# Hybrid block: gated delta rule, S5 scan, output projection, Winograd-form feed-forward

A Trainium2 kernel in Tile, and a series of changes to it. Each change is traced through the code, then its result is given.

The kernel normalizes prompt and sample tokens, runs a convolution, a gated delta rule per head and an S5 state-space branch, and spills intermediates to DRAM tiles such as `scr_o` and `scr_z`. The float32 products of the output projection and the feed-forward are made on TensorE from high and low `F32R` halves in three matmuls by `mm3`, with weights streamed through `unit`. In `w_out`, `block` accumulates in PSUM banks of tag "m" while a `hook` interleaves other work; `firsts`, `turn` and `scaled` then normalize `acc` tiles and transpose them through banks of tag "x" into `vals`. `step` combines the `vals` blocks in place into the Winograd operands `T1` to `T4`, and `put` splits all but `T4` into pairs, most of them in buffers of tag "slot". Semaphores are generated from the recorded tile accesses, and the `bufs` of each tag bound how many of its tiles are live.

## The inputs

The reference program's inputs, by name, type and shape:

~~~text
x_prompt: float32 [1, 512, 2048]
x_sample: float32 [8, 16, 2048]
state_conv_qkv: float32 [1, 8, 3, 3072]
state_delta: float32 [1, 8, 8, 128, 128]
state_s5_re: float32 [1, 8, 64, 64]
state_s5_im: float32 [1, 8, 64, 64]
meta_tokens: float32 [16, 2048]
ln_in_g: float32 [2048]
ln_in_b: float32 [2048]
w_in: float32 [1, 2048, 5136]
conv_w: float32 [1, 4, 3072]
dn_a_log: float32 [1, 8]
dn_dt_bias: float32 [1, 8]
dn_norm_w: float32 [1, 128]
s5_a_re: float32 [1, 64, 64]
s5_a_im: float32 [1, 64, 64]
s5_log_dt: float32 [1, 64]
s5_b_re: float32 [1, 64, 64, 16]
s5_b_im: float32 [1, 64, 64, 16]
s5_c_re: float32 [1, 64, 16, 64]
s5_c_im: float32 [1, 64, 16, 64]
s5_d: float32 [1, 1024]
s5_w_glu: float32 [1, 1024, 1024]
s5_b_glu: float32 [1, 1024]
w_out: float32 [1, 2048, 2048]
ln1_g: float32 [1, 2048]
ln1_b: float32 [1, 2048]
ffn_w_gate: float32 [1, 2048, 5632]
ffn_w_up: float32 [1, 2048, 5632]
ffn_w_down: float32 [1, 5632, 2048]
ln2_g: float32 [1, 2048]
ln2_b: float32 [1, 2048]
~~~

## The kernel

This version passes the check below. Parts that the changes do not touch are left out, as marked.

~~~python
import math
from contextlib import ExitStack
import numpy as np
import concourse.bass as bass
import concourse.tile as tile
from concourse import mybir
F32 = mybir.dt.float32
F32R = mybir.dt.float32r
I32 = mybir.dt.int32
AF = mybir.ActivationFunctionType
ALU = mybir.AluOpType
PSUM = bass.MemoryType.PSUM
DRAM = bass.MemoryType.DRAM
P = 128
D = 2048
KT = D // P
NMETA, NPR, NSB, NSL = 16, 512, 8, 16
TP = NMETA + NPR
T = TP + NSB * NSL
TO = T - NMETA
H = 8
QKV = 3072
COL_Z, COL_A, COL_U = 3072, 4096, 4112
FH = 5632
NG, NP_, NH = 64, 64, 16
LN_EPS, RMS_EPS = 1e-5, 1e-6
ALPHA = 2.0 ** 0.25
MAGIC = 12582912.0
UNITS = [(0, 112), (112, 112), (224, 112), (336, 96), (432, 96), (528, 128)]
SU = 5
XPW = 3 + TP + NSB * 19
YCW = XPW - 3
EXT = 1 + TP // 4 + NSB * 5
NCH = TO // 4
SPLIT = (256, 384)
HT = TO // 2
ROUNDS = [(0, 4), (4, 4), (8, 4), (12, 4), (16, 4)]
LAST = [(0, 448), (448, 192)]
XCOLS = [[(0, 0, 128)], [(0, 128, 128)], [(0, 256, 64), (64, 576, 64)], [(0, 320, 128)], [(0, 448, 128)]]
BLK = 129 * P
GROUPS = [(0, 3, 112), (3, 5, 96), (5, 6, 128)]
TWO_PI = 2.0 * math.pi
CONST = {}
def _consts():
# ... lines 45 to 60 left out
    parts["cidx"] = np.tile(cidx[None, :], (P, 1))
# ... lines 62 to 67 left out
CONSTS = _consts()
def bc(ap, shape):
    return ap.to_broadcast(shape)
class Builder:
    def __init__(self, tc, io, stop=None):
        self.tc, self.nc, self.io, self.stop = tc, tc.nc, io, stop
        self.units = []
        self.issued = []
        self.quads = []
        self.raws = []
    def rsqrt(self, pool, x, shape, tag):
        v = self.nc.vector
        y = pool.tile([P] + shape[1:], I32, name=f"{tag}_y", tag=f"{tag}_y")
        t = pool.tile([P] + shape[1:], F32, name=f"{tag}_t", tag=f"{tag}_t")
        n = shape[0]
        yi, tt = y[:n], t[:n]
        yf = yi.bitcast(F32)
        v.tensor_scalar(yi, x.bitcast(I32), -0.5, float(0x5F3759DF), op0=ALU.mult, op1=ALU.add)
        for _ in range(3):
            v.scalar_tensor_tensor(tt, yf, -0.5, yf, op0=ALU.mult, op1=ALU.mult)
            v.tensor_tensor(tt, tt, x, op=ALU.mult)
            v.scalar_tensor_tensor(yf, tt, 1.5, yf, op0=ALU.add, op1=ALU.mult)
        return yf
    def exp(self, pool, out, x, shape, tag):
# ... lines 92 to 94 left out
        nn = pool.tile(full, F32, name=f"{tag}_n", tag=f"{tag}_n")[:n]
        r = pool.tile(full, F32, name=f"{tag}_r", tag=f"{tag}_r")[:n]
        q = pool.tile(full, F32, name=f"{tag}_q", tag=f"{tag}_q")[:n]
        ei = pool.tile(full, I32, name=f"{tag}_e", tag=f"{tag}_e")[:n]
# ... lines 99 to 109 left out
    def push(self, src, kn, n):
        def make():
            raw = self.wp.tile([P, 1024], F32, name="raw", tag="raw", bufs=2)[:, : kn * n]
            self.nc.sync.dma_start(raw.rearrange("p (k n) -> p k n", n=n), src)
            return self.halves(raw, n)
        self.units.append(make)
    def halves(self, val, n):
        nc = self.nc
        w = val.shape[1]
        hi = self.wp.tile([P, 1024], F32R, name="whi", tag="whi", bufs=3)[:, :w]
        lo = self.wp.tile([P, 1024], F32R, name="wlo", tag="wlo", bufs=3)[:, :w]
        nc.scalar.activation(hi, val, AF.Copy)
        nc.vector.tensor_sub(lo, val, hi.bitcast(F32))
        return hi.rearrange("p (k n) -> p k n", n=n), lo.rearrange("p (k n) -> p k n", n=n)
    def unit(self, ahead=2):
        while self.units and len(self.issued) < 1 + ahead:
            self.issued.append(self.units.pop(0)())
        return self.issued.pop(0)
    def push_quad(self, blocks, kn, n):
# ... lines 129 to 133 left out
        def raw(nm):
            i = at + names.index(nm)
            self.load_quads(i)
            return self.raws[i]
        def total(key, x, y, op):
            o = self.wp.tile([P, 1024], F32, name="raw", tag="raw", bufs=2)[:, : kn * n]
            self.nc.vector.tensor_tensor(o, x, y, op=op)
            st[key] = o
            return o
# ... lines 143 to 155 left out
    def load_quads(self, upto):
        while len(self.raws) <= min(upto, len(self.quads) - 1):
            src, kn, n = self.quads[len(self.raws)]
            r = self.rawp.tile([P, 1024], F32, name="rq", tag="rq", bufs=self.nrq)[:, : kn * n]
            self.nc.sync.dma_start(r.rearrange("p (k n) -> p k n", n=n), src)
            self.raws.append(r)
    def ln_stats(self, pool, st, n, tag):
        v = self.nc.vector
        mv = pool.tile([P, 2], F32, name=f"{tag}_mv", tag=f"{tag}_mv")
        v.bn_aggr(mv[:n], st[:n])
        ve = pool.tile([P, 1], F32, name=f"{tag}_ve", tag=f"{tag}_ve")
        v.tensor_scalar(ve[:n], mv[:n, 1:2], LN_EPS, None, op0=ALU.add)
        rs = self.rsqrt(pool, ve[:n], [n, 1], tag)
        return mv[:n, 0:1], rs
    def build(self):
        tc, nc, io = self.tc, self.nc, self.io
        with ExitStack() as ctx:
            self.dr = ctx.enter_context(tc.tile_pool(name="dr", bufs=1, space=DRAM))
            self.scr_u = self.dr.tile([1024, 4, EXT], F32, name="scr_u")
            self.scr_y = self.dr.tile([1024, 4, NCH], F32, name="scr_y")
            self.scr_o = self.dr.tile([1024, TO], F32, name="scr_o")
            self.scr_z = self.dr.tile([1024, TO], F32, name="scr_z")
            self.scr_kq = [self.dr.tile([P, 2, T], F32, name=f"scr_kq{h}") for h in range(H)]
            self.scr_v = [self.dr.tile([P, T], F32, name=f"scr_v{h}") for h in range(H)]
            self.scr_g = [self.dr.tile([6, BLK], F32, name=f"scr_g{i}") for i in range(2)]
            self.scr_r = [self.dr.tile([2, 6, BLK], F32, name=f"scr_r{i}") for i in range(2)]
            self.scr_x = self.dr.tile([2, 8, P, TO], F32, name="scr_x")
            self.scr_h = self.dr.tile([20, P, 7, HT], F32, name="scr_h")
            self.scr_f = self.dr.tile([8, P, HT], F32, name="scr_f")
            self.scr_t = self.dr.tile([2, P, 4, HT], F32, name="scr_t")
            self.gctx = ctx.enter_context(ExitStack())
            self.cp = ctx.enter_context(tc.tile_pool(name="cp", bufs=1, reuse_waits="tile"))
            self.par = ctx.enter_context(tc.tile_pool(name="par", bufs=1, reuse_waits="tile"))
            self.wp = ctx.enter_context(tc.tile_pool(name="wp", bufs=1, reuse_waits="tile"))
# ... lines 190 to 195 left out
    def load_consts(self):
        self.ident = self.cp.tile([P, P], F32, name="ident")
        self.nc.sync.dma_start(self.ident, self.io["consts"][:, :P])
    def late_consts(self):
        self.nc.sync.dma_start(self.consts, self.io["consts"][:, P:])
    def c(self, name, n=None, m=None):
        at, w = CONST[name]
        if name == "ident":
            return self.ident[: (n or P), : (m or P)]
        return self.consts[: (n or P), at - P : at - P + (m or w)]
    def queue_units(self):
        w = self.io["w_in"][0].rearrange("(k p) n -> p k n", p=P)
        def col(at, n):
            for u in range(2):
                self.push(w[:, 8 * u : 8 * u + 8, at : at + n], 8, n)
# ... lines 211 to 222 left out
        def out_units(n):
            for u in range(8):
                self.push(wo[:, 2 * u : 2 * u + 2, 512 * n : 512 * n + 512], 2, 512)
# ... lines 226 to 229 left out
        def half(name):
            return io_view(self.io[name][0])
# ... lines 232 to 254 left out
    def phase_a(self):
        tc, nc, io = self.tc, self.nc, self.io
        with ExitStack() as ctx:
            hp = ctx.enter_context(tc.tile_pool(name="hp", bufs=1, reuse_waits="tile"))
            self.consts = hp.tile([P, CONSTS.shape[1] - P], F32, name="consts")
            self.apar = hp
            self.h_hi = hp.tile([P, KT, T], F32R, name="h_hi")
            self.h_lo = hp.tile([P, KT, T], F32R, name="h_lo")
            self.pj = ctx.enter_context(tc.tile_pool(name="pj", bufs=2, space=PSUM, reuse_waits="tile"))
            self.sm = ctx.enter_context(tc.tile_pool(name="sm", bufs=2, space=PSUM, reuse_waits="tile"))
            with tc.tile_pool(name="s5", bufs=1, side="right", reuse_waits="tile") as self.s5p:
                with tc.tile_pool(name="boot", bufs=1, reuse_waits="tile") as bp:
                    self.boot(bp)
                with tc.tile_pool(name="boot2", bufs=1, reuse_waits="tile") as bp:
# ... lines 269 to 271 left out
                with tc.tile_pool(name="dsc", bufs=1, reuse_waits="tile") as bp:
                    self.decay_scalars(bp)
                self.cv = ctx.enter_context(tc.tile_pool(name="cv", bufs=1, reuse_waits="tile"))
                self.co = self.cv.tile([P, 24, 27], F32, name="co")
                with tc.tile_pool(name="s5w", bufs=1, side="right", reuse_waits="tile") as self.s5p:
# ... lines 277 to 281 left out
            with tc.tile_pool(name="dl", bufs=1, side="right", reuse_waits="tile") as self.dl:
# ... lines 283 to 290 left out
            self.gp = self.gctx.enter_context(tc.tile_pool(name="gelu", bufs=1, side="right", reuse_waits="tile"))
            self.gelu()
    def pst(self, stage="prep"):
        return self.sm.tile([P, 512], F32, name=f"ps_{stage}", tag=stage)
    def transpose(self, out, in_):
        k = in_.shape[0]
        self.nc.tensor.transpose(out, in_, self.c("ident", k, k))
    def boot(self, bp):
# ... lines 299 to 301 left out
        vr = bp.tile([P, P], F32, name="vr")
# ... lines 303 to 308 left out
        self.cols = par.tile([P, 41], F32, name="cols")
        a.activation(self.cols, ps[:, :41], AF.Copy)
        gcol, bcol = self.cols[:, 0:16], self.cols[:, 16:32]
        self.lnst = par.tile([P, 5, 2], F32, name="lnst")
# ... lines 313 to 315 left out
        for i, (src, c0, n) in enumerate(tiles):
            xt = bp.tile([P, D], F32, name="xt", tag="xt", bufs=3)
            nc.sync.dma_start(xt[:n], src)
            st = bp.tile([P, 4, 6], F32, name="st", tag="st", bufs=2)
# ... lines 320 to 326 left out
            val = bp.tile([P, KT, P], F32, name="val", tag="val", bufs=2)
# ... lines 328 to 338 left out
        zt = bp.tile([P, 6 * 129], F32, name="zt")
# ... lines 340 to 343 left out
        self.dnw = self.apar.tile([P, 1], F32, name="dnw")
        v.tensor_scalar(self.dnw, self.cols[:, 40:41], 0.5, None, op0=ALU.mult)
        self.bglu = par.tile([P, 8], F32, name="bglu")
        v.tensor_scalar(self.bglu, self.cols[:, 32:40], 0.5, None, op0=ALU.mult)
    def project(self, cols, evac, lo=0, n=328, m=P, ku=2):
        nc = self.nc
        ps = [self.pj.tile([P, 512], F32, name=f"pj{i}", tag="pj") for i in range(2)]
# ... lines 351 to 361 left out
    def decay_scalars(self, dl):
        nc, io, par = self.nc, self.io, self.par
        v, a = nc.vector, nc.scalar
        ab = dl.tile([16, T], F32, name="ab", tag="ab", bufs=1)
        def evac(ps):
            a.activation(ab[:, 0:328], ps[0][:16, :328], AF.Copy)
            a.activation(ab[:, 328:656], ps[1][:16, :328], AF.Copy)
        self.project(None, evac, m=16)
        row = self.apar.tile([P, 16], F32, name="abrow")
# ... lines 371 to 375 left out
        at = dl.tile([P, 6, 16], F32, name="abt", tag="abt")
        a.activation(at.rearrange("p u c -> p (u c)"), ps[:, :96], AF.Copy)
        self.beta = self.apar.tile([P, 6, 8], F32, name="beta")
        a.activation(self.beta, at[:, :, 8:16], AF.Tanh, scale=0.5)
        v.tensor_scalar(self.beta, self.beta, 0.5, 0.5, op0=ALU.mult, op1=ALU.add)
        x = dl.tile([P, 6, 8], F32, name="spx", tag="spx")
        v.tensor_tensor(x, at[:, :, 0:8], row[:, None, 0:8].to_broadcast([P, 6, 8]), op=ALU.add)
        ein = dl.tile([P, 56], F32, name="ein", tag="ein")
# ... lines 384 to 386 left out
        eo = dl.tile([P, 56], F32, name="eo", tag="eo")
        self.exp(dl, eo, ein, [P, 56], "ex1")
        e = eo[:, 0:48]
        s = dl.tile([P, 48], F32, name="lps", tag="lps")
        w = dl.tile([P, 48], F32, name="lpw", tag="lpw")
        q = dl.tile([P, 48], F32, name="lpq", tag="lpq")
# ... lines 393 to 403 left out
        self.g = self.apar.tile([P, 6, 8], F32, name="g")
# ... lines 405 to 413 left out
        gm = dl.tile([P, 8, 8], F32, name="gm", tag="gm")
        v.tensor_tensor(gm, g[:, 5, :, None].to_broadcast([P, 8, 8]), self.c("bm")[:, None, :].to_broadcast([P, 8, 8]), op=ALU.mult)
        mm(ps[:, 96:160], self.c("ones"), gm.rearrange("p h b -> p (h b)"), start=True, stop=True)
        gs = self.apar.tile([P, 160], F32, name="gs")
        a.activation(gs, ps[:, :160], AF.Copy)
        self.gc = gs[:, 0:48].rearrange("p (u h) -> p u h", h=8)
        ei = dl.tile([P, 200], F32, name="ei2", tag="ei2")
# ... lines 421 to 425 left out
        ee = self.apar.tile([P, 200], F32, name="ee")
# ... lines 427 to 431 left out
    def conv(self, m, out):
        nc, dl, io = self.nc, self.cv, self.io
        v, a, g = nc.vector, nc.scalar, nc.gpsimd
        xp = dl.tile([P, XPW], F32, name="xp", tag="xp", bufs=2)
# ... lines 436 to 438 left out
        def evac(ps):
            a.activation(xp[:, 3:331], ps[0][:, :328], AF.Copy)
            a.activation(xp[:, 331:531], ps[1][:, :200], AF.Copy)
            a.activation(smp[:, :, 3:19], ps[1][:, 200:328].rearrange("p (b c) -> p b c", c=16), AF.Copy)
# ... lines 443 to 445 left out
        yc = dl.tile([P, XPW], F32, name="yc", tag="yc", bufs=1)
# ... lines 447 to 451 left out
        dst = dl.tile([P, T], F32, name="cd", tag="cd", bufs=2)
# ... lines 453 to 458 left out
    def conv_rows(self):
        nc, io, cv = self.nc, self.io, self.cv
        for q in range(6):
# ... lines 462 to 464 left out
            ct = cv.tile([27, 512], F32, name="ct", tag="ct", bufs=2)
# ... lines 466 to 469 left out
    def qkv(self, h):
        self.conv(h, self.scr_kq[h][:, 1])
        self.conv(8 + h, self.scr_kq[h][:, 0])
        self.conv(16 + h, self.scr_v[h])
    def diag(self, flat, nb):
        return flat[0 : nb * 16 * 129].rearrange("(b x) -> b x", x=16 * 129)[:, : 16 * P].rearrange(
            "b (j i) -> b j i", i=P)[:, :, 0:16]
    def inv16(self, h, gt, rt, tt):
# ... lines 478 to 481 left out
        blk = dl.tile([nb, 16, 16], F32, name="blk", tag="blk", bufs=1)
        ti = dl.tile([nb, 2, 16, 16], F32, name="ti", tag="ti", bufs=1)
        pr = dl.tile([nb, 225], F32, name="pr", tag="pr", bufs=1)
# ... lines 485 to 510 left out
    def delta(self, h):
# ... lines 512 to 514 left out
        kq = dl.tile([P, 2, T], F32, name="kq", tag="kq", bufs=2)
        vf = dl.tile([P, T], F32, name="vf", tag="vf", bufs=2)
        nc.sync.dma_start(kq, self.scr_kq[h])
        nc.sync.dma_start(vf, self.scr_v[h])
        def per_unit(name, bufs=2):
            return dl.tile([P, 6, P], F32, name=name, tag=name, bufs=bufs)
        gt, qk, kd, vc, rt, tt = (per_unit(x) for x in ("gt", "qk", "kd", "vc", "rt", "tt"))
        def tmp(name, bufs=2):
            return dl.tile([P, P], F32, name=name, tag=name, bufs=bufs)
        ss = dl.tile([P, 2, 6], F32, name="ss", tag="ss", bufs=2)
        v.memset(ss, 1.0)
        for u, (c0, n) in enumerate(UNITS):
# ... lines 527 to 538 left out
            p3 = self.pst("prep")
            for j, src in enumerate((kq[:, 0, cs], kq[:, 1, cs], vf[:, cs])):
                self.transpose(p3[:n, j * P : (j + 1) * P], src)
            for j in range(2):
# ... lines 543 to 545 left out
        v.tensor_scalar(ss, ss, RMS_EPS, None, op0=ALU.add)
        nk = self.rsqrt(dl, ss[:, 0], [P, 6], "nrm")
        fc = dl.tile([P, 4, 6], F32, name="fc", tag="fc", bufs=2)
        s_, ink, neg, qe = fc[:, 0], fc[:, 1], fc[:, 2], fc[:, 3]
# ... lines 550 to 561 left out
        for lv in (16, 32, 64):
            for u0, u1, n in GROUPS[:2]:
                k = u1 - u0
                gm = dl.tile([P, 3, P], F32, name="gmk", tag="gmk", bufs=2)
                pp = dl.tile([P, 3, P], F32, name="pp", tag="pp", bufs=2)
                g.tensor_tensor(gm[:n, :k, :n], gt[:n, u0:u1, :n], self.c(f"lv{lv}", n, n)[:, None, :].to_broadcast([n, k, n]), op=ALU.mult)
                ps = self.pst("inv")
                for i in range(k):
                    mm(ps[:n, i * P : i * P + n], gm[:n, i, :n], tt[:n, u0 + i, :n], start=True, stop=True)
                view = lambda x: x[:n, : k * P].rearrange("p (u i) -> p u i", i=P)[:, :, :n]
                a.activation(pp[:n, :k, :n], view(ps), AF.Copy)
                ps = self.pst("inv")
# ... lines 574 to 581 left out
        sb = dl.tile([P, 8, P], F32, name="sb", tag="sb", bufs=1)
        nc.sync.dma_start(sb, io["state_delta"][0, :, h].rearrange("b d e -> d b e"))
        ms = dl.tile([P, 6], F32, name="ms", tag="ms", bufs=2)
        v.memset(ms, 1.0)
        s_prev = None
        for u, (c0, n) in enumerate(UNITS):
            cs = slice(c0, c0 + n)
            rhs = vc[:n, u]
            if u == SU:
# ... lines 591 to 594 left out
                kqs = dl.tile([P, 2, P], F32, name="kqs", tag="kqs", bufs=1)
# ... lines 596 to 608 left out
            ps = self.pst("seq")
# ... lines 610 to 612 left out
            po = self.pst("seq")
# ... lines 614 to 620 left out
            if u == SU:
                for q in range(2):
                    xm = dl.tile([P, 4, P], F32, name="xm", tag="xm", bufs=1)
# ... lines 624 to 631 left out
            else:
                ps = self.pst("seq")
                mm(ps[:, :P], kd[:n, u], x[:n], start=True, stop=True)
                s_new = dl.tile([P, P], F32, name="st", tag="st", bufs=3)
# ... lines 636 to 642 left out
        v.tensor_scalar(ms, ms, 1.0 / P, None, op0=ALU.mult)
        v.tensor_tensor(ms, ms, qe, op=ALU.add)
        f = self.rsqrt(dl, ms, [P, 6], "rms")
        of = dl.tile([P, TO], F32, name="of", tag="of", bufs=1)
        for u0, u1, n in GROUPS:
# ... lines 648 to 655 left out
    def project_z(self, h):
        nc, dl = self.nc, self.cv
        zs = dl.tile([P, TO], F32, name="zs", tag="cd", bufs=2)
        def evac(ps):
            for i in range(2):
                s = zs[:, 320 * i : 320 * i + 320]
                nc.scalar.activation(s, ps[i][:, :320], AF.Tanh, scale=0.5)
                nc.vector.scalar_tensor_tensor(s, s, 1.0, ps[i][:, :320], op0=ALU.add, op1=ALU.mult)
        self.project(None, evac, lo=NMETA, n=320)
        nc.sync.dma_start(self.scr_z[h * P : (h + 1) * P], zs)
    def s5_boot(self, bp):
        nc, io, par, sp = self.nc, self.io, self.par, self.s5p
        v, a, g = nc.vector, nc.scalar, nc.gpsimd
        cw = bp.tile([P, P], F32, name="cw")
# ... lines 670 to 672 left out
        self.cw = self.apar.tile([P, 4, 24], F32, name="cwc")
        a.activation(self.cw.rearrange("p i m -> p (i m)"), ps[:, :96], AF.Copy, scale=0.5)
        self.sc = self.apar.tile([P, 24, 24], F32, name="scT")
        for q in range(3):
            sc = bp.tile([24, 1024], F32, name="sc", tag="lrow", bufs=3)
# ... lines 678 to 683 left out
        rows = bp.tile([32, 4, P], F32, name="rows")
        nc.scalar.dma_start(rows[:, 0], io["s5_a_re"][0].rearrange(two, g=2))
        nc.scalar.dma_start(rows[:, 1], io["s5_a_im"][0].rearrange(two, g=2))
        ld = bp.tile([32, 2], F32, name="ld")
        nc.scalar.dma_start(ld, io["s5_log_dt"][0].rearrange("(t g) -> t g", g=2))
        v.tensor_copy(rows[:, 2].rearrange("t (g p) -> t g p", g=2), ld[:, :, None].to_broadcast([32, 2, 64]))
        dsrc = bp.tile([32, 32], F32, name="dsrc")
# ... lines 691 to 695 left out
        pt = sp.tile([P, 4, 32], F32, name="s5par")
# ... lines 697 to 699 left out
        def small(name, n=32):
            return bp.tile([P, n], F32, name=name)
# ... lines 702 to 710 left out
        c1 = 6.28125
        c2 = float(np.float32(TWO_PI - c1))
        c3 = float(np.float32(TWO_PI - c1 - c2))
        v.tensor_scalar(nn, th, 1.0 / TWO_PI, MAGIC, op0=ALU.mult, op1=ALU.add)
        v.tensor_scalar(nn, nn, -MAGIC, None, op0=ALU.add)
# ... lines 716 to 720 left out
        self.halfpi = self.apar.tile([P, 1], F32, name="halfpi")
# ... lines 722 to 726 left out
        self.lam = sp.tile([P, 2, 32], F32, name="lam")
# ... lines 728 to 730 left out
        self.r4 = sp.tile([P, 32], F32, name="r4")
        v.tensor_tensor(self.r4, mag, mag, op=ALU.mult)
        v.tensor_tensor(self.r4, self.r4, self.r4, op=ALU.mult)
        self.f4 = sp.tile([P, 3, 32], F32, name="f4")
# ... lines 735 to 738 left out
        fh = sp.tile([P, 32], F32R, name="fh")
# ... lines 740 to 757 left out
        bt = bp.tile([P, 2, 32, 16], F32, name="bt")
        for i, nm in enumerate(("s5_b_re", "s5_b_im")):
            bn = bp.tile([32, 2048], F32, name="bn", tag="bn", bufs=1)
# ... lines 761 to 766 left out
        self.bb = sp.tile([P, 2, 32, 16], F32, name="bb")
        x1 = bp.tile([P, 2, 32, 16], F32, name="x1b")
        x2 = bp.tile([P, 2, 32, 16], F32, name="x2b")
# ... lines 770 to 774 left out
        self.ct = sp.tile([P, 2, 32, 16], F32, name="ctm")
        for i, nm in enumerate(("s5_c_re", "s5_c_im")):
            ps = self.pst()
            for q in range(4):
                cn = bp.tile([16, 1024], F32, name="cn", tag="lrow", bufs=3)
# ... lines 780 to 783 left out
        self.x0 = sp.tile([P, 2, 8, 32], F32, name="x0")
        ps = self.pst()
        for i, nm in enumerate(("state_s5_re", "state_s5_im")):
            sv = io[nm][0].rearrange("b (t g) p -> (b t) (g p)", g=2)
            for q in range(2):
                xr = bp.tile([P, P], F32, name="xr", tag="xr", bufs=4)
# ... lines 790 to 792 left out
        self.fin = sp.tile([P, 2, 9, 32], F32, name="fin")
    def s5_work(self):
        sp, g = self.s5p, self.nc.gpsimd
        self.uf = [sp.tile([P, 4, EXT], F32, name=f"uf{i}") for i in range(2)]
        self.hz = [sp.tile([P, 2, 4, 8, 32], F32, name=f"hz{i}") for i in range(2)]
        self.bp4 = [sp.tile([P, 2, 4, 4, 32], F32, name=f"bp4{i}") for i in range(2)]
        self.dk = [sp.tile([P, 2, EXT], F32, name=f"dk{i}") for i in range(2)]
        for t in self.uf + self.hz + self.bp4 + self.dk:
            g.memset(t, 0.0)
# ... lines 802 to 805 left out
        def evac(ps):
            a.activation(uf[:, :, 1:83], ps[0][:, :328].rearrange("p (c j) -> p j c", j=4), AF.Copy)
            a.activation(uf[:, :, 83:133], ps[1][:, :200].rearrange("p (c j) -> p j c", j=4), AF.Copy)
            a.activation(uf[:, :, 133:173].rearrange("p j (b c) -> p j b c", c=5)[:, :, :, 1:5],
                         ps[1][:, 200:328].rearrange("p (b c j) -> p j b c", b=8, j=4), AF.Copy)
        self.project(None, evac)
        nc.sync.dma_start(self.scr_u[m * P : (m + 1) * P], uf)
    def powers(self, m, base, out, qs, conj, tag):
# ... lines 814 to 818 left out
        for k, q in enumerate(qs):
            if k:
                x1 = sp.tile([P, 2, 4, 16], F32, name="pw1", tag="pw1", bufs=1)
                x2 = sp.tile([P, 2, 4, 16], F32, name="pw2", tag="pw2", bufs=1)
                nx = sp.tile([P, 2, 4, 16], F32, name="pwn", tag="pwn", bufs=2)
# ... lines 824 to 832 left out
    def s5_tiles(self, m):
# ... lines 834 to 839 left out
        es = sp.tile([P, 4, EXT], F32, name="es", tag="es", bufs=2)
        ec = sp.tile([P, 4, EXT], F32, name="ec", tag="ec", bufs=2)
# ... lines 842 to 854 left out
        for t in range(4):
            tt = 4 * m + t
            u4 = sp.tile([P, EXT], F32, name="u4", tag="u4", bufs=2)
# ... lines 858 to 861 left out
            gt = sp.tile([P, 2, P], F32, name="gt", tag="gt", bufs=2)
# ... lines 863 to 868 left out
            mt = sp.tile([P, P], F32, name="mt", tag="mt", bufs=2)
# ... lines 870 to 874 left out
            z = sp.tile([P, 2 * EXT], F32, name="z", tag="z", bufs=2)
            x2 = sp.tile([P, 2 * EXT], F32, name="x2", tag="x2", bufs=5)
            s = sp.tile([P, 2 * EXT], F32, name="s", tag="s", bufs=2)
# ... lines 878 to 899 left out
            yo = sp.tile([P, NCH], F32, name="yo", tag="yo", bufs=2)
# ... lines 901 to 903 left out
    def s5_finals(self):
        nc, io, sp = self.nc, self.io, self.s5p
        a = nc.scalar
        for c, nm in enumerate(("s5r", "s5i")):
# ... lines 908 to 911 left out
            fo = sp.tile([P, 3, P], F32, name="fo", tag="gt", bufs=2)
# ... lines 913 to 918 left out
    def parts(self, name, pool, kn):
        return [[pool.tile([P, kn, w], F32R, name=f"{name}{i}{c}", tag=f"act{i}{c}") for c in "hl"]
                for i, w in enumerate(SPLIT)]
# ... lines 922 to 937 left out
    def gelu(self):
# ... lines 939 to 941 left out
        for m in range(8):
            yf = dl.tile([P, 4, NCH], F32, name="yf", tag="xp", bufs=2)
            t = dl.tile([P, 4, NCH], F32, name="gt_", tag="xp", bufs=2)
            nc.sync.dma_start(yf, self.scr_y[m * P : (m + 1) * P])
            a.activation(t, yf, AF.Square)
            v.tensor_scalar(t, t, 0.044715, 1.0, op0=ALU.mult, op1=ALU.add)
            v.tensor_tensor(t, t, yf, op=ALU.mult)
            a.activation(t, t, AF.Tanh, scale=math.sqrt(2.0 / math.pi))
            v.scalar_tensor_tensor(t, t, 1.0, yf, op0=ALU.add, op1=ALU.mult)
            self.split(self.gel, m, t.rearrange("p j c -> p c j"), SPLIT)
    def mm3(self, out, sh, sl, mh, ml, first, last):
        mm = self.nc.tensor.matmul
        mm(out, sh, mh, start=first, stop=False)
        mm(out, sh, ml, start=False, stop=False)
        mm(out, sl, mh, start=False, stop=last)
    def gate(self, h):
        nc = self.nc
        o = self.wk.tile([P, TO], F32, name="go", tag="wk", bufs=4)
        z = self.wk.tile([P, TO], F32, name="gz", tag="wk", bufs=4)
        nc.sync.dma_start(o, self.scr_o[h * P : (h + 1) * P])
        nc.sync.dma_start(z, self.scr_z[h * P : (h + 1) * P])
        nc.vector.tensor_tensor(o, o, z, op=ALU.mult)
        self.split(self.mix, h, o, [P] * 5)
    def glu(self, m):
        nc = self.nc
        whi, wlo = self.unit()
        val = self.wk.tile([P, TO], F32, name="gv", tag="wk", bufs=4)
        at = 0
        for i, w in enumerate(SPLIT):
# ... lines 971 to 974 left out
            e = self.wk.tile([P, 384], F32, name="ge", tag="ge", bufs=2)[:, :w]
# ... lines 976 to 981 left out
    def bank(self, tag):
        return self.pb.tile([P, 512], F32, name=f"pb_{tag}", tag=tag, bufs={"m": 6, "x": 2}[tag])
    def acc_bank(self):
        return self.bank("m")
    def slot(self, name, shape):
        return self.actp.tile(shape, F32R, name=name, tag="slot", bufs=10)
    def phase_b(self):
        tc, nc, io = self.tc, self.nc, self.io
        with ExitStack() as ctx:
            self.nrq = 5
            self.rawp = ctx.enter_context(tc.tile_pool(name="rawp", bufs=1, reuse_waits="tile"))
            self.actx = ctx.enter_context(ExitStack())
            self.actp = self.actx.enter_context(tc.tile_pool(name="act", bufs=1, reuse_waits="tile"))
            self.pb = ctx.enter_context(tc.tile_pool(name="pb", bufs=2, space=PSUM, reuse_waits="tile"))
            self.mix = [[self.slot(f"mix{t}{c}", [P, KT, P]) for c in "hl"] for t in range(5)]
            with tc.tile_pool(name="wk", bufs=1, reuse_waits="tile") as self.wk:
                for m in range(8):
# ... lines 999 to 1002 left out
    def xsrc(self, t):
        if t < 4:
            return self.io["x_prompt"][0, P * t : P * t + P]
        return self.io["x_sample"].rearrange("b t d -> (b t) d")
    def row(self, rp, name, ap, scale):
        r = rp.tile([P, D], F32, name=f"row_{name}", tag="row", bufs=2)
        self.nc.sync.dma_start(r, ap.to_broadcast([P, D]))
        if scale is not None:
            self.nc.scalar.activation(r, r, AF.Copy, scale=scale)
        return r
    def ln_cols(self, pool, stats, tag):
        v = self.nc.vector
        n = len(stats)
        mv = pool.tile([P, n, 2], F32, name=f"{tag}_mv")
        h = pool.tile([P, n], F32, name=f"{tag}_h")
        y = pool.tile([P, n], I32, name=f"{tag}_y")
        t = pool.tile([P, n], F32, name=f"{tag}_t")
        nm = pool.tile([P, n], F32, name=f"{tag}_nm")
        yf = y.bitcast(F32)
        cols = range(n)
        c = lambda x, i: x[:, i : i + 1]
        for i in cols:
            v.bn_aggr(mv[:, i], stats[i])
        v.tensor_scalar(h, mv[:, :, 1], LN_EPS, -0.5, op0=ALU.add, op1=ALU.mult)
        v.tensor_scalar(y, h.bitcast(I32), -0.5, float(0x5F3759DF - 2**22 - 2**30), op0=ALU.mult, op1=ALU.add)
        for _ in range(3):
            for i in cols:
                v.scalar_tensor_tensor(c(t, i), c(yf, i), c(h, i), c(yf, i), op0=ALU.mult, op1=ALU.mult)
            v.scalar_tensor_tensor(yf, t, 1.5, yf, op0=ALU.add, op1=ALU.mult)
        v.scalar_tensor_tensor(nm, mv[:, :, 0], -1.0, yf, op0=ALU.mult, op1=ALU.mult)
        return [(c(yf, i), c(nm, i)) for i in cols]
    def w_out(self):
        tc, nc, io = self.tc, self.nc, self.io
        v, a = nc.vector, nc.scalar
        with tc.tile_pool(name="acc", bufs=1, side="right", reuse_waits="tile") as ap:
            acc = [ap.tile([P, D], F32, name=f"acc{t}", tag="acc", bufs=6) for t in range(5)]
            stt = [ap.tile([P, 4, 6], F32, name=f"stt{t}") for t in range(5)]
            col1 = ap.tile([P, 32], F32, name="col1")
            vr = ap.tile([32, P], F32, name="vr1")
# ... lines 1042 to 1047 left out
            for src, scale in ((io["ln_in_g"], 1.0), (io["ln_in_b"], ALPHA)):
                for c in range(2):
                    r = self.rawp.tile([P, 1024], F32, name="rq", tag="rq", bufs=self.nrq)
                    nc.sync.dma_start(r, src[None, 1024 * c : 1024 * c + 1024].to_broadcast([P, 1024]))
                    if scale != 1.0:
                        a.activation(r, r, AF.Copy, scale=scale)
                    rows.append(r)
            def residual(t):
                x = acc[t]
                nc.sync.dma_start(x, self.xsrc(t))
                v.tensor_scalar(x, x, self.lnst[:, t, 0:1], self.lnst[:, t, 1:2], op0=ALU.subtract, op1=ALU.mult)
                for c in range(2):
                    s = x[:, 1024 * c : 1024 * c + 1024]
                    v.tensor_tensor(s, s, rows[c], op=ALU.mult)
                    v.tensor_tensor(s, s, rows[2 + c], op=ALU.add)
            def block(n, toks, hook=None):
                ps = {t: self.bank("m") for t in toks}
                for u in range(8):
                    whi, wlo = self.unit()
                    for t in toks:
                        hi, lo = self.mix[t]
                        for k in range(2):
                            kk = 2 * u + k
                            self.mm3(ps[t], hi[:, kk], lo[:, kk], whi[:, k], wlo[:, k], kk == 0, kk == KT - 1)
                    if hook:
                        hook()
                for t in toks:
                    s = acc[t][:, 512 * n : 512 * n + 512]
                    v.tensor_tensor(s, s, ps[t], op=ALU.add)
                    v.bn_stats(stt[t][:, n], s)
            vals = {}
            def scaled(t, f):
                a.activation(acc[t], acc[t], AF.Identity, scale=f[0], bias=f[1])
                vals[t] = ap.tile([P, KT, P], F32, name=f"val{t}", tag="acc", bufs=6)
            def turn(t, q):
                ps = self.bank("x")
                for k in range(4):
                    self.transpose(ps[:, k * P : k * P + P], acc[t][:, (4 * q + k) * P : (4 * q + k + 1) * P])
                def copy():
                    for k in range(4 * q, 4 * q + 4):
                        o, i_ = vals[t][:, k], ps[:, (k % 4) * P : (k % 4 + 1) * P]
                        if k % 2:
                            v.tensor_scalar(o, i_, col1[:, k : k + 1], col1[:, 16 + k : 17 + k], op0=ALU.mult, op1=ALU.add)
                        else:
                            a.activation(o, i_, AF.Identity, scale=col1[:, k : k + 1], bias=col1[:, 16 + k : 17 + k])
                    if q == 3:
                        for at, c0, w in XCOLS[t]:
                            for c in range(2):
                                nc.sync.dma_start(self.scr_x[c].rearrange("k p n -> p k n")[:, :, c0 : c0 + w], vals[t][:, 8 * c : 8 * c + 8, at : at + w])
                return copy
            def put(nm, src, c0, w):
                hi, lo = (x[:, :, c0 : c0 + w] for x in self.x1[nm])
                a.activation(hi, src, AF.Copy)
                v.tensor_sub(lo, src, hi.bitcast(F32))
            def halves(i):
                (ta, tb), c0, w = ((0, 3), (1, 4), (2, 2))[i], P * i, P if i < 2 else 64
                return vals[ta][:, :, 0:w], vals[tb][:, :, P - w : P], c0, w
            def step(nm, i):
                x, y, c0, w = halves(i)
                if nm == "T1":
                    o = x[:, 0:8]
                    v.tensor_sub(o, y[:, 0:8], o)
                elif nm == "T2":
                    o = x[:, 0:8]
                    v.tensor_sub(o, y[:, 8:16], o)
                elif nm == "T3":
                    o = y[:, 0:8]
                    v.tensor_sub(o, y[:, 8:16], o)
                elif nm == "B22":
                    o = y[:, 8:16]
                elif nm == "T4":
                    o = x[:, 8:16]
                    v.tensor_sub(o, o, x[:, 0:8])
                    nc.sync.dma_start(self.scr_f.rearrange("k p n -> p k n")[:, :, c0 : c0 + w], o)
                    return
                put(nm, o, c0, w)
            def residuals():
                yield
                for t in range(5):
                    residual(t)
                    yield
            def firsts():
                f = self.ln_cols(ap, stt[0:3], "ln1a")
                for nm in ("B11", "B21"):
                    self.x1[nm] = tuple(self.slot(f"{nm}{x}", [P, 8, HT]) for x in "hl")
                scaled(0, f[0])
                yield
                copies, puts = [], []
                for g in range(13):
                    if g < 12:
                        copies.append(turn(g // 4, g % 4))
                    if g > 0:
                        copies.pop(0)()
                    if g % 4 == 1 and g < 9:
                        scaled(g // 4 + 1, f[g // 4 + 1])
                    if puts:
                        puts.pop(0)()
                    if g % 4 == 0 and g:
                        t = g // 4 - 1
                        w = P if t < 2 else 64
                        for c, nm in enumerate(("B11", "B21")):
                            puts.append(lambda c=c, nm=nm, t=t, w=w: put(nm, vals[t][:, 8 * c : 8 * c + 8, 0:w], P * t, w))
                    yield
                for x in puts:
                    x()
                yield
                self.x1["T1"] = tuple(self.slot(f"T1{x}", [P, 8, HT]) for x in "hl")
                step("T1", 2)
                step("T3", 2)
                yield
            def run(gen):
                return lambda: next(gen, None)
            block(0, range(5), run(residuals()))
            block(1, range(5))
            block(2, (0, 1, 2))
            block(3, (0, 1, 2))
            gen = firsts()
            block(2, (3, 4), run(gen))
            block(3, (3, 4), run(gen))
            for _ in gen:
                pass
            for nm in ("T2", "B22"):
                self.x1[nm] = tuple(self.slot(f"{nm}{x}", [P, 8, HT]) for x in "hl")
            f = self.ln_cols(ap, stt[3:5], "ln1b")
            scaled(3, f[0])
            scaled(4, f[1])
            self.early = {}
            copies = []
            todo = [(0, "B11", 3, 0), (0, "B21", 3, 2), (1, "B11", 4, 0), (1, "B21", 4, 2)]
            steps = [("T2", 2), ("T1", 0), ("B22", 2), ("T1", 1)]
            for (mat, nm, t, q), st in zip(todo, steps):
                self.early[mat, nm] = self.x1prod(nm)
                while copies:
                    copies.pop(0)()
                copies += [turn(t, q), turn(t, q + 1)]
                step(*st)
            for x in copies:
                x()
            for st in [("T2", 0), ("T2", 1), ("T3", 0), ("T3", 1), ("B22", 0), ("B22", 1), ("T4", 2), ("T4", 0), ("T4", 1)]:
                step(*st)
    def sums(self, t):
        v = self.nc.vector
        v.tensor_sub(t[:, 0], t[:, 7], t[:, 1])
        v.tensor_sub(t[:, 3], t[:, 4], t[:, 0])
        v.tensor_sub(t[:, 5], t[:, 4], t[:, 7])
        v.tensor_sub(t[:, 6], t[:, 2], t[:, 3])
    def x1prod(self, nm):
        hi, lo = self.x1[nm]
        return self.product(self.unit(), lambda k: (hi[:, k], lo[:, k]), 8)
    def ffn(self):
        tc, nc, io = self.tc, self.nc, self.io
        v, a = nc.vector, nc.scalar
        self.x1 = {}
        with tc.tile_pool(name="tx3", bufs=1, side="right", reuse_waits="tile") as tx:
            self.x1["T3"] = tuple(tx.tile([P, 8, HT], F32R, name=f"T3{x}") for x in "hl")
# ... lines 1203 to 1205 left out
            with tc.tile_pool(name="tx4", bufs=1, side="right", reuse_waits="tile") as tx4:
                hi, lo = self.x1["T4"] = tuple(tx4.tile([P, 8, HT], F32R, name=f"T4{x}") for x in "hl")
                with tc.tile_pool(name="ff", bufs=1, side="right", reuse_waits="tile") as fp:
                    t = fp.tile([P, 8, HT], F32, name="hq", tag="hq", bufs=1)
# ... lines 1210 to 1213 left out
        with tc.tile_pool(name="accf", bufs=1, side="right", reuse_waits="tile") as ap:
            acc = [ap.tile([P, 2, 2, TO], F32, name=f"acf{q}") for q in range(4)]
            with tc.tile_pool(name="dq", bufs=1, side="right", reuse_waits="tile") as dq:
                self.down(acc, dq)
            with tc.tile_pool(name="rows2", bufs=1, side="right", reuse_waits="tile") as rp:
                g2 = self.row(rp, "g2", io["ln2_g"], None)
                b2 = self.row(rp, "b2", io["ln2_b"], None)
                with tc.tile_pool(name="tail", bufs=1, reuse_waits="tile") as tp:
                    self.finish(acc, tp, g2, b2)
    def product(self, w, x, kn, cols=None):
        ps = self.bank("m")[:, :HT]
        whi, wlo = w
        for k in range(kn):
            s = (slice(None), k) if cols is None else (slice(None), k, cols)
            xh, xl = x(k)
            self.mm3(ps, whi[s], wlo[s], xh, xl, k == 0, k == kn - 1)
        return ps
    def gate_up(self, fp):
        nc = self.nc
        v, a = nc.vector, nc.scalar
        def tile_(name, bufs):
            return fp.tile([P, HT], F32, name=name, tag=name, bufs=bufs)
        def prod(j, mat, nm):
            return self.early.pop((mat, nm)) if j == 0 and (mat, nm) in self.early else self.x1prod(nm)
        def plus(x, y):
            t = tile_("s", 6)
            v.tensor_tensor(t, x, y, op=ALU.add)
            return t
        def early(j, g):
            at, w, n = ((0, 3, 3), (3, 4, 2))[g]
            x = self.slot("hp", [P, 2, w, HT])
            for c in range(0, w, n):
                t = self.rawp.tile([P, 1024], F32, name="rq", tag="rq", bufs=self.nrq)[:, : n * HT].rearrange("p (a n) -> p a n", n=HT)
                nc.sync.dma_start(t, self.scr_h[j, :, at + c : at + c + n])
                a.activation(x[:, 0, c : c + n], t, AF.Copy)
                v.tensor_sub(x[:, 1, c : c + n], t, x[:, 0, c : c + n].bitcast(F32))
            self.hid[j][g] = (x[:, 0], x[:, 1])
        self.hid = {j: [None, None] for j in range(22)}
        for j in range(22):
            sg = {}
            hq = fp.tile([P, 8, HT], F32, name="hq", tag="hq", bufs=1)
            for mat in range(2):
                def use(quad, x):
                    if mat == 0:
                        t = tile_("th", 2)
                        a.activation(t, x, AF.Tanh, scale=0.5)
                        sg[quad] = tile_("sg", 6)
                        v.scalar_tensor_tensor(sg[quad], t, 1.0, x, op0=ALU.add, op1=ALU.mult)
                    else:
                        at = {"11": 1, "21": 2, "22": 4, "12": 7}[quad] if j < 20 else int(quad[0]) * 2 + int(quad[1]) - 3
                        v.scalar_tensor_tensor(hq[:, at], sg[quad], 0.5, x, op0=ALU.mult, op1=ALU.mult)
                final = j == 21 and mat == 1
                def begin(*groups):
                    if final:
                        for k, g in groups:
                            early(k, g)
# ... lines 1270 to 1289 left out
    def down(self, acc, dq):
        nc = self.nc
        v, a = nc.vector, nc.scalar
        def load(j, g):
            at, w = ((0, 3), (3, 4))[g]
            t = dq.tile([P, 4, HT], F32, name="lq", tag="lq", bufs=4)[:, :w]
            nc.sync.dma_start(t, self.scr_h[j, :, at : at + w])
            x = self.slot("hp", [P, 2, w, HT])
            a.activation(x[:, 0], t, AF.Copy)
            v.tensor_sub(x[:, 1], t, x[:, 0].bitcast(F32))
            self.hid[j][g] = (x[:, 0], x[:, 1])
# ... lines 1301 to 1328 left out
    def differ(self, x):
        v = self.nc.vector
        one, two = x[:, 1, :, HT:], x[:, 0, :, HT:]
        v.tensor_sub(two, one, two)
        v.tensor_sub(x[:, 1, :, :HT], one, x[:, 1, :, :HT])
    def tail_load(self, dq):
        nc = self.nc
        self.hidt = []
        for j in range(2):
            t = dq.tile([P, 4, HT], F32, name="lq", tag="lq", bufs=4)
# ... lines 1339 to 1344 left out
    def finish(self, acc, tp, g2, b2):
# ... lines 1346 to 1348 left out
        def turn(t, q):
            if q == 0:
                x2[t] = self.actp.tile([P, D], F32, name=f"x2{t}", tag="slot", bufs=10)
                st2[t] = tp.tile([P, 4, 6], F32, name=f"st2{t}")
            ps = self.bank("x")
            f = acc[q].rearrange("p a b n -> p (a b) n")
            if len(XCOLS[t]) == 1:
                src = f[:, :, XCOLS[t][0][1] : XCOLS[t][0][1] + P]
            else:
                src = tp.tile([P, 4, P], F32, name="gather", tag="gather", bufs=1)
                for at, c0, w in XCOLS[t]:
                    a.activation(src[:, :, at : at + w], f[:, :, c0 : c0 + w], AF.Copy)
            for k in range(4):
                self.transpose(ps[:, P * k : P * k + P], src[:, k])
            v.bn_stats(st2[t][:, q], ps)
            a.activation(x2[t][:, 512 * q : 512 * q + 512], ps, AF.Copy)
        def factors(ts):
            return dict(zip(ts, self.ln_cols(tp, [st2[t] for t in ts], f"ln2{len(ts)}")))
        def norm(t, f, pool):
            rs, nm = f[t]
            dst = io["o_y_p"][0, P * t : P * t + P] if t < 4 else io["o_y_s"].rearrange("b t d -> (b t) d")
# ... lines 1370 to 1380 left out
        for at, w in LAST:
            todo = list(toks)
            toks = (0, 1, 3) if at == 0 else (4, 2)
            for d in range(8):
                if at == 0 and d % 2 == 0:
                    f = acc[d // 2].rearrange("p a b n -> p (a b) n")
                    for i in range(2):
                        xq = tp.tile([P, 2, TO], F32, name="xq2", tag="xq2", bufs=2)
# ... lines 1389 to 1409 left out
_INS = ["x_prompt", "x_sample", "state_conv_qkv", "state_delta", "state_s5_re", "state_s5_im", "meta_tokens",
# ... lines 1411 to 1413 left out
_OUTS = [("o_y_p", (1, 512, D)), ("o_y_s", (8, 16, D)), ("o_conv_p", (1, 1, 3, QKV)), ("o_delta_p", (1, 1, 8, P, P)),
         ("o_s5r_p", (1, 1, 64, 64)), ("o_s5i_p", (1, 1, 64, 64)), ("o_conv_s", (1, 8, 3, QKV)),
         ("o_delta_s", (1, 8, 8, P, P)), ("o_s5r_s", (1, 8, 64, 64)), ("o_s5i_s", (1, 8, 64, 64))]
def kernel(**inputs):
# ... lines 1418 to 1421 left out
    for name in _INS:
        a = np.ascontiguousarray(inputs[name])
        arrays[f"in_{name}"] = a
        io[name] = nc.dram_tensor(f"in_{name}", a.shape, mybir.dt.from_np(a.dtype), kind="ExternalInput").ap()
    arrays["in_consts"] = CONSTS
    io["consts"] = nc.dram_tensor("in_consts", CONSTS.shape, F32, kind="ExternalInput").ap()
    for name, shape in _OUTS:
        io[name] = nc.dram_tensor(name, shape, F32, kind="ExternalOutput").ap()
# ... lines 1430 to 1434 left out
~~~

## The check

Each version is built for the chip and then run in the instruction-level simulator with its race detector on. The run must end, and the outputs must be finite and agree with the reference within bounds. A version can fail by a data race (a PSUM bank conflict among them), a semaphore race, a deadlock, NaN or inf, wrong values, a read of memory that it has not written, or a refusal by the build. The simulator fills memory that was never written with NaN and refuses most reads of bytes that still belong to an earlier tile. Tile gives a tile its slot at its first write; tiles of one tag take their slots in the order in which the code first writes them, while other ready work may be reordered; a deadlock over slots is found when the kernel is built.

## Change 1, to the kernel above

~~~diff
--- before.py
+++ after.py
@@ -1150,41 +1150,51 @@
                     yield
                 for x in puts:
                     x()
-                yield
-                self.x1["T1"] = tuple(self.slot(f"T1{x}", [P, 8, HT]) for x in "hl")
-                step("T1", 2)
-                step("T3", 2)
-                yield
+                    yield
             def run(gen):
                 return lambda: next(gen, None)
             block(0, range(5), run(residuals()))
             block(1, range(5))
             block(2, (0, 1, 2))
             block(3, (0, 1, 2))
-            gen = firsts()
-            block(2, (3, 4), run(gen))
-            block(3, (3, 4), run(gen))
-            for _ in gen:
-                pass
-            for nm in ("T2", "B22"):
+            hook = run(firsts())
+            block(2, (3, 4), hook)
+            block(3, (3, 4), hook)
+            for nm in ("T1", "T2", "B22"):
                 self.x1[nm] = tuple(self.slot(f"{nm}{x}", [P, 8, HT]) for x in "hl")
-            f = self.ln_cols(ap, stt[3:5], "ln1b")
-            scaled(3, f[0])
-            scaled(4, f[1])
-            self.early = {}
-            copies = []
-            todo = [(0, "B11", 3, 0), (0, "B21", 3, 2), (1, "B11", 4, 0), (1, "B21", 4, 2)]
-            steps = [("T2", 2), ("T1", 0), ("B22", 2), ("T1", 1)]
-            for (mat, nm, t, q), st in zip(todo, steps):
-                self.early[mat, nm] = self.x1prod(nm)
-                while copies:
-                    copies.pop(0)()
-                copies += [turn(t, q), turn(t, q + 1)]
-                step(*st)
-            for x in copies:
-                x()
-            for st in [("T2", 0), ("T2", 1), ("T3", 0), ("T3", 1), ("B22", 0), ("B22", 1), ("T4", 2), ("T4", 0), ("T4", 1)]:
-                step(*st)
+            with tc.manual_schedule():
+                f = self.ln_cols(ap, stt[3:5], "ln1b")
+                for t in (3, 4):
+                    scaled(t, f[t - 3])
+                self.early = {(0, "B11"): self.x1prod("B11")}
+                order = ("T1", "T2", "T3", "B22", "T4")
+                step("T1", 2)
+                copies = [turn(3, 0), turn(3, 1)]
+                self.early[0, "B21"] = self.x1prod("B21")
+                copies.pop(0)()
+                copies.append(turn(4, 0))
+                copies.pop(0)()
+                copies.append(turn(4, 1))
+                step("T1", 0)
+                self.early[1, "B11"] = self.x1prod("B11")
+                copies.pop(0)()
+                copies.append(turn(3, 2))
+                copies.pop(0)()
+                copies.append(turn(3, 3))
+                step("T1", 1)
+                self.early[1, "B21"] = self.x1prod("B21")
+                copies.pop(0)()
+                copies.append(turn(4, 2))
+                copies.pop(0)()
+                copies.append(turn(4, 3))
+                step("T2", 2)
+                step("T2", 0)
+                copies.pop(0)()
+                copies.pop(0)()
+                step("T2", 1)
+                for nm in order[2:]:
+                    for i in (2, 0, 1):
+                        step(nm, i)
     def sums(self, t):
         v = self.nc.vector
         v.tensor_sub(t[:, 0], t[:, 7], t[:, 1])
~~~

The change drops the `T1` and `T3` steps from `firsts`, gives each remaining `put` its own `yield`, and places the later products, turns and steps under `tc.manual_schedule()` with token tiles 3 and 4 alternating. Two things are to be checked: whether the sixteen `hook` calls run every `put` of `firsts`, and whether `vals[4]` can get an `acc` slot at its first write in that order.

`firsts` yields once before its loop and 13 times in `for g in range(13)`, so calls 2 to 14 run g = 0 to 12. `puts` gains two entries at g = 4, 8 and 12; four are popped at g = 5, 6, 9 and 10. Calls 15 and 16 run the remaining two. Two `block` calls make eight `hook` calls each, so every `put` runs.

Tag "acc" has `bufs=6`. The closure of `turn(4, 0)` makes the first write to `vals[4]`, while `acc[3]`, `acc[4]` and `vals[0]` to `vals[3]` hold all six slots. `acc[3]` is still to be read by `turn(3, 2)` and `turn(3, 3)`, which stand after that closure. The last steps on the older `vals`, `step("T2", 2)` among them, also stand after it, and `tc.manual_schedule()` keeps the written order.

`turn(3, 2)` needs a bank of tag "x", which has two. `turn(4, 0)` and `turn(4, 1)` hold both until their closures write `vals[4]`. So `vals[4]` waits for `acc[3]`, `acc[3]` for `turn(3, 2)`, `turn(3, 2)` for a bank, and the bank for the write to `vals[4]`: a deadlock.

Verdict: it deadlocks.

Result: the version deadlocked.

~~~text
DeadlockException: Deadlock detected!
Tile rq_15127 (needed by I-15128, InstDMACopy from kernel.py::160) is waiting for a slot of tag 'rq' (without tag= or offset=, a tile's tag is its name) of pool 'rawp' (bufs=5); all of that tag's slots are held by rq_14681, rq_14701, rq_14852, rq_14854, rq_15125.
Tile pb_x_14891 (needed by I-14892, InstMatmult from kernel.py::297) is waiting for a slot of tag 'x' of pool 'pb' (bufs=2); all of that tag's slots are held by pb_x_14835, pb_x_14844.
Tile val4_14755 (needed by I-14887, InstActivation from kernel.py::1092) is waiting for a slot of tag 'acc' of pool 'acc' (bufs=6); all of that tag's slots are held by acc3_13202, acc4_13203, val0_14312, val1_14364, val2_14476, val3_14753.
If the tiles on a line above must be live at the same time, raise bufs= for their tag or give some of them another tag.
[cut]
~~~

## Change 2, to the kernel above

This one passes the check and is taken as given; later changes start from it.

~~~diff
--- before.py
+++ after.py
@@ -1150,41 +1150,36 @@
                     yield
                 for x in puts:
                     x()
-                yield
-                self.x1["T1"] = tuple(self.slot(f"T1{x}", [P, 8, HT]) for x in "hl")
-                step("T1", 2)
-                step("T3", 2)
-                yield
+                    yield
             def run(gen):
                 return lambda: next(gen, None)
             block(0, range(5), run(residuals()))
             block(1, range(5))
             block(2, (0, 1, 2))
             block(3, (0, 1, 2))
-            gen = firsts()
-            block(2, (3, 4), run(gen))
-            block(3, (3, 4), run(gen))
-            for _ in gen:
-                pass
-            for nm in ("T2", "B22"):
+            hook = run(firsts())
+            block(2, (3, 4), hook)
+            block(3, (3, 4), hook)
+            for nm in ("T1", "T2", "B22"):
                 self.x1[nm] = tuple(self.slot(f"{nm}{x}", [P, 8, HT]) for x in "hl")
-            f = self.ln_cols(ap, stt[3:5], "ln1b")
-            scaled(3, f[0])
-            scaled(4, f[1])
-            self.early = {}
-            copies = []
-            todo = [(0, "B11", 3, 0), (0, "B21", 3, 2), (1, "B11", 4, 0), (1, "B21", 4, 2)]
-            steps = [("T2", 2), ("T1", 0), ("B22", 2), ("T1", 1)]
-            for (mat, nm, t, q), st in zip(todo, steps):
-                self.early[mat, nm] = self.x1prod(nm)
-                while copies:
-                    copies.pop(0)()
-                copies += [turn(t, q), turn(t, q + 1)]
-                step(*st)
-            for x in copies:
-                x()
-            for st in [("T2", 0), ("T2", 1), ("T3", 0), ("T3", 1), ("B22", 0), ("B22", 1), ("T4", 2), ("T4", 0), ("T4", 1)]:
-                step(*st)
+            with tc.manual_schedule():
+                f = self.ln_cols(ap, stt[3:5], "ln1b")
+                scaled(3, f[0])
+                scaled(4, f[1])
+                self.early = {}
+                copies = []
+                todo = [(0, "B11", 3, 0), (0, "B21", 3, 2), (1, "B11", 4, 0), (1, "B21", 4, 2)]
+                steps = [("T1", 2), ("T1", 0), ("T2", 2), ("T1", 1)]
+                for (mat, nm, t, q), st in zip(todo, steps):
+                    self.early[mat, nm] = self.x1prod(nm)
+                    while copies:
+                        copies.pop(0)()
+                    copies += [turn(t, q), turn(t, q + 1)]
+                    step(*st)
+                for x in copies:
+                    x()
+                for st in [("T2", 0), ("T2", 1)] + [(nm, i) for nm in ("T3", "B22", "T4") for i in (2, 0, 1)]:
+                    step(*st)
     def sums(self, t):
         v = self.nc.vector
         v.tensor_sub(t[:, 0], t[:, 7], t[:, 1])
~~~

## Change 3, on top of change 2

~~~diff
--- before.py
+++ after.py
@@ -1014,23 +1014,14 @@
         v = self.nc.vector
         n = len(stats)
         mv = pool.tile([P, n, 2], F32, name=f"{tag}_mv")
-        h = pool.tile([P, n], F32, name=f"{tag}_h")
-        y = pool.tile([P, n], I32, name=f"{tag}_y")
-        t = pool.tile([P, n], F32, name=f"{tag}_t")
+        for i, st in enumerate(stats):
+            v.bn_aggr(mv[:, i], st)
+        ve = pool.tile([P, n], F32, name=f"{tag}_ve")
+        v.tensor_scalar(ve, mv[:, :, 1], LN_EPS, None, op0=ALU.add)
+        rs = self.rsqrt(pool, ve, [P, n], tag)
         nm = pool.tile([P, n], F32, name=f"{tag}_nm")
-        yf = y.bitcast(F32)
-        cols = range(n)
-        c = lambda x, i: x[:, i : i + 1]
-        for i in cols:
-            v.bn_aggr(mv[:, i], stats[i])
-        v.tensor_scalar(h, mv[:, :, 1], LN_EPS, -0.5, op0=ALU.add, op1=ALU.mult)
-        v.tensor_scalar(y, h.bitcast(I32), -0.5, float(0x5F3759DF - 2**22 - 2**30), op0=ALU.mult, op1=ALU.add)
-        for _ in range(3):
-            for i in cols:
-                v.scalar_tensor_tensor(c(t, i), c(yf, i), c(h, i), c(yf, i), op0=ALU.mult, op1=ALU.mult)
-            v.scalar_tensor_tensor(yf, t, 1.5, yf, op0=ALU.add, op1=ALU.mult)
-        v.scalar_tensor_tensor(nm, mv[:, :, 0], -1.0, yf, op0=ALU.mult, op1=ALU.mult)
-        return [(c(yf, i), c(nm, i)) for i in cols]
+        v.scalar_tensor_tensor(nm, mv[:, :, 0], -1.0, rs, op0=ALU.mult, op1=ALU.mult)
+        return [(rs[:, i : i + 1], nm[:, i : i + 1]) for i in range(n)]
     def w_out(self):
         tc, nc, io = self.tc, self.nc, self.io
         v, a = nc.vector, nc.scalar
@@ -1150,7 +1141,11 @@
                     yield
                 for x in puts:
                     x()
-                    yield
+                yield
+                self.x1["T1"] = tuple(self.slot(f"T1{x}", [P, 8, HT]) for x in "hl")
+                step("T1", 2)
+                step("T3", 2)
+                yield
             def run(gen):
                 return lambda: next(gen, None)
             block(0, range(5), run(residuals()))
@@ -1162,24 +1157,38 @@
             block(3, (3, 4), hook)
             for nm in ("T1", "T2", "B22"):
                 self.x1[nm] = tuple(self.slot(f"{nm}{x}", [P, 8, HT]) for x in "hl")
-            with tc.manual_schedule():
-                f = self.ln_cols(ap, stt[3:5], "ln1b")
-                scaled(3, f[0])
-                scaled(4, f[1])
-                self.early = {}
-                copies = []
-                todo = [(0, "B11", 3, 0), (0, "B21", 3, 2), (1, "B11", 4, 0), (1, "B21", 4, 2)]
-                steps = [("T1", 2), ("T1", 0), ("T2", 2), ("T1", 1)]
-                for (mat, nm, t, q), st in zip(todo, steps):
-                    self.early[mat, nm] = self.x1prod(nm)
-                    while copies:
-                        copies.pop(0)()
-                    copies += [turn(t, q), turn(t, q + 1)]
-                    step(*st)
-                for x in copies:
-                    x()
-                for st in [("T2", 0), ("T2", 1)] + [(nm, i) for nm in ("T3", "B22", "T4") for i in (2, 0, 1)]:
-                    step(*st)
+            self.early = {(0, "B11"): self.x1prod("B11")}
+            f = self.ln_cols(ap, stt[3:5], "ln1b")
+            for t in (3, 4):
+                scaled(t, f[t - 3])
+            order = ("T1", "T2", "T3", "B22", "T4")
+            step("T1", 2)
+            copies = [turn(3, 0), turn(3, 1)]
+            self.early[0, "B21"] = self.x1prod("B21")
+            copies.pop(0)()
+            copies.append(turn(4, 0))
+            copies.pop(0)()
+            copies.append(turn(4, 1))
+            step("T1", 0)
+            self.early[1, "B11"] = self.x1prod("B11")
+            copies.pop(0)()
+            copies.append(turn(3, 2))
+            copies.pop(0)()
+            copies.append(turn(3, 3))
+            step("T1", 1)
+            self.early[1, "B21"] = self.x1prod("B21")
+            copies.pop(0)()
+            copies.append(turn(4, 2))
+            copies.pop(0)()
+            copies.append(turn(4, 3))
+            step("T2", 2)
+            step("T2", 0)
+            copies.pop(0)()
+            copies.pop(0)()
+            step("T2", 1)
+            for nm in order[2:]:
+                for i in (2, 0, 1):
+                    step(nm, i)
     def sums(self, t):
         v = self.nc.vector
         v.tensor_sub(t[:, 0], t[:, 7], t[:, 1])
~~~

The change computes `ln_cols` through `rsqrt`, puts a `T1` allocation and the steps `T1` and `T3` at index 2 back into `firsts`, and replaces the manual schedule with an unrolled, alternating order. Two things are to be checked: whether `T1` and `T3` each transform `vals[2]` exactly once, and whether `vals[4]` can get an `acc` slot at its first write.

`firsts` yields once before its loop, 13 times in it and once after the last puts, so hook call 16 runs `step("T1", 2)` and `step("T3", 2)`. Write the blocks of `vals[2]` as B11 and B12 in planes 0:8, and B22 in `y[:, 8:16]`. That call leaves B12 - B11 in `x[:, 0:8]` and B22 - B12 in `y[:, 0:8]`. Later `self.x1["T1"]` is bound to new tiles and `step("T1", 2)` runs again: the new `T1` receives (B22 - B12) - (B12 - B11). `T2` and `T4` build on it, and the second `step("T3", 2)` yields B22 - (B22 - B12) = B12.

At the first write of `vals[4]`, `acc[3]`, `acc[4]` and `vals[0]` to `vals[3]` hold the six "acc" slots. No manual order remains here. The index-2 steps touch no `vals` but `vals[2]`, so they are ready work that can go ahead, and after `("T4", 2)` that slot is free. The build passes.

Columns 256 to 319 of `T1` to `T4` are wrong. They belong to prompt rows 256 to 383, so `o_y_p` is wrong.

Verdict: it gives wrong values.

Result: the version gave wrong values.

~~~text
output 0 (1, 512, 2048): relative error 4.230e-01 (under 2e-2 is asked for); farthest at (0, 357, 1364): -39.88387680053711 for 45.43154525756836
output 1 (8, 16, 2048): relative error 1.501e-06 (under 2e-2 is asked for); farthest at (3, 8, 801): -14.511467933654785 for -14.511260986328125
output 2 (1, 1, 3, 3072): relative error 4.526e-07 (under 2e-2 is asked for); farthest at (0, 0, 2, 1606): 2.7487223148345947 for 2.7487244606018066
output 3 (1, 1, 8, 128, 128): relative error 1.215e-06 (under 2e-2 is asked for); farthest at (0, 0, 5, 22, 95): 0.8225369453430176 for 0.8225394487380981
output 4 (1, 1, 64, 64): relative error 4.822e-07 (under 2e-2 is asked for); farthest at (0, 0, 26, 0): 0.05320030078291893 for 0.05320032313466072
[cut]
~~~

## Change 4, on top of change 2

~~~diff
--- before.py
+++ after.py
@@ -1150,7 +1150,11 @@
                     yield
                 for x in puts:
                     x()
-                    yield
+                yield
+                self.x1["T1"] = tuple(self.slot(f"T1{x}", [P, 8, HT]) for x in "hl")
+                step("T1", 2)
+                step("T3", 2)
+                yield
             def run(gen):
                 return lambda: next(gen, None)
             block(0, range(5), run(residuals()))
~~~

The change replaces the `yield` after each remaining `put` in `firsts` with a single one, followed by a `T1` allocation, the steps `T1` and `T3` at index 2, and another `yield`. Two things are to be checked: whether the `slot` tiles, `T1` included, fit the ten buffers in first-write order, and whether `T1` and `T3` each transform `vals[2]` exactly once.

Tag "slot" has `bufs=10`, all held at first by the five `mix` pairs. `block(3, (0, 1, 2))` ends the use of three pairs, six buffers: `B11` and `B21` take four and the `T1` of `firsts` takes two. After `block(3, (3, 4))` the other four `mix` buffers are free. The loop over `("T1", "T2", "B22")` binds a second `T1`, so the first has no reader after its `put` and returns two. Six buffers meet three new pairs, so the tag fits.

`firsts` now yields 1 + 13 + 1 times before the restored steps, so hook call 16 executes `step("T1", 2)` and `step("T3", 2)`. Both also remain in the later lists. The first pair leaves B12 - B11 in `x[:, 0:8]` of `vals[2]` and B22 - B12 in `y[:, 0:8]`. The second `T1` then stores (B22 - B12) - (B12 - B11) in the tiles that stay bound, and `T2` and `T4` inherit it. The second `T3` stores B22 - (B22 - B12) = B12.

These are columns 256 to 319 of each operand, from `vals[2]`, prompt rows 256 to 383. The feed-forward takes wrong operands there, and `o_y_p` is wrong.

Verdict: it gives wrong values.

Result: the version gave wrong values.

~~~text
output 0 (1, 512, 2048): relative error 4.230e-01 (under 2e-2 is asked for); farthest at (0, 357, 1364): -39.883880615234375 for 45.43154525756836
output 1 (8, 16, 2048): relative error 1.500e-06 (under 2e-2 is asked for); farthest at (3, 8, 801): -14.511470794677734 for -14.511260986328125
output 2 (1, 1, 3, 3072): relative error 4.526e-07 (under 2e-2 is asked for); farthest at (0, 0, 2, 1606): 2.7487223148345947 for 2.7487244606018066
output 3 (1, 1, 8, 128, 128): relative error 1.215e-06 (under 2e-2 is asked for); farthest at (0, 0, 5, 22, 95): 0.8225369453430176 for 0.8225394487380981
output 4 (1, 1, 64, 64): relative error 4.822e-07 (under 2e-2 is asked for); farthest at (0, 0, 26, 0): 0.05320030078291893 for 0.05320032313466072
[cut]
~~~
